# A change to a kernel

A Trainium2 kernel in raw Bass. Each change is traced through the code before it is run; then its result is given, and at the end why.

## The inputs

From the reference program:

~~~python
D_MODEL = 1024
BATCH = 1
SEQ = 256
DEPTH = 2
CHUNK = 64
QBLK = 128
HEAD_DIM = 64
NORM_EPS = 1e-6
A_HEADS = 4
A_QK_WIDTH = A_HEADS * 2 * HEAD_DIM
A_VDIM = 2 * HEAD_DIM
A_WIDTH = A_HEADS * A_VDIM
B_HEADS = 8
B_WIDTH = B_HEADS * HEAD_DIM
C_HEADS = 8
C_KV_HEADS = 2
C_GROUP = C_HEADS // C_KV_HEADS
C_WIDTH = C_HEADS * HEAD_DIM
C_KV_WIDTH = C_KV_HEADS * HEAD_DIM
WINDOW = 128
WIN_CHUNKS = WINDOW // CHUNK
D_HEADS = 8
D_WIDTH = D_HEADS * HEAD_DIM
D_LEFT_CHUNKS = 8
D_BAND = (D_LEFT_CHUNKS + 1) * CHUNK
REL_MAX = 256
REL_SIZE = REL_MAX + CHUNK
EVEN_SPLITS = (A_QK_WIDTH, A_QK_WIDTH, A_WIDTH, A_WIDTH, B_WIDTH, B_WIDTH, B_WIDTH, B_WIDTH, B_HEADS)
ODD_SPLITS = (C_WIDTH, C_KV_WIDTH, C_KV_WIDTH, C_WIDTH, D_WIDTH, D_WIDTH, D_WIDTH, D_WIDTH)
P_EVEN = sum(EVEN_SPLITS)
P_ODD = sum(ODD_SPLITS)
MIX_EVEN = A_WIDTH + B_WIDTH
MIX_ODD = C_WIDTH + D_WIDTH
N_MIXERS = 2
ROPE_THETA = 500000.0
EPS = 1e-6
A_HEADS_2 = 16
A_KV_HEADS = 4
A_HEAD_DIM = 64
B_V = 64
def setup_inputs(seed=0):
    out = dict(first_inputs(seed))
    for name, value in second_inputs(seed + 1).items():
        if name != "x":
            out[name + "_2"] = value
    return out
def setup_inputs(seed=0):
    import zlib
    import numpy as np
    out = dict(_drawn_inputs(seed))
    spreads = {}
    factors = {'a_lambda_k2': 5.091,
     'c_q_norm_g': 2.712,
     'c_sinks': 5.803,
     'd_q_norm_g': 3.039,
     'd_k_norm_g': 3.623,
     'b_q_norm_2': 8.0,
     'b_kv_norm_2': 8.0,
     'final_norm_2': 2.856}
    for name, (base, spread) in spreads.items():
        noise = np.random.default_rng([zlib.crc32(name.encode()), seed]).standard_normal(out[name].shape)
        drawn = base * np.exp(spread * noise) if base else spread * noise
        out[name] = jnp.asarray(drawn.astype(out[name].dtype))
    for name, factor in factors.items():
        out[name] = (out[name] * factor).astype(out[name].dtype)
    return out
~~~

## The kernel

This version passes the check below. Parts that the changes do not touch are left out, as marked.

~~~python
import math
from contextlib import ExitStack
import numpy as np
import concourse.bass as bass
from concourse import mybir
from concourse.alu_op_type import AluOpType as ALU
F32 = mybir.dt.float32
F32R = mybir.dt.float32r
I32 = mybir.dt.int32
ACT = mybir.ActivationFunctionType
AX = mybir.AxisListType
P = 128
SEQ = 256
T = SEQ // P
DM = 1024
KC = DM // P
HD = 64
# ... lines 18 to 21 left out
N_EVEN, N_ODD, N_DSA, N_MLA = 4104, 3328, 2120, 672
Q_LORA, KV_LORA, ROPE = 384, 256, 32
Q_UP, KV_UP = 1536, 2048
FF_BLOCKS = 8
TOPK = 64
BLOCK = 512
# ... lines 28 to 30 left out
R_LAM, R_FB, R_SINK, R_FREQ = 0, 256, 264, 272
ROW_PARAMS = R_FREQ + 24
def weight_units():
    units, first = [], {}
    def columns(stage, matrix, kind, start, end, width, kc=KC, split=1, row=0):
        first.setdefault(stage, len(units))
        for c in range(start, end, width):
            w = min(width, end - c)
            units.append((matrix, kind, row, kc, c, w, [(i * (w // split), w // split) for i in range(split)]))
    for start, end in ((4096, N_EVEN), (0, 512), (512, 1024), (1024, 1536), (2048, 2560), (2560, 3072), (3072, 3584),
                       (1536, 2048), (3584, 4096)):
        columns("even_in", "even_in", "z", start, end, BLOCK)
    columns("even_out", "even_out", "x", 0, DM, BLOCK)
# ... lines 44 to 51 stand in the diff
        for b in range(FF_BLOCKS + 1):
            if b < FF_BLOCKS:
                units.append((f"up{m}", "up", 0, KC, b * BLOCK, BLOCK, [(0, 256), (256, 256)]))
            if b:
                units.append((f"down{m}", "down", 4 * (b - 1), 4, 0, DM, [(0, DM)]))
    mlp(0)
    columns("mla_in_rest", "mla_in", "z", 512, N_MLA, BLOCK)
# ... lines 59 to 64 left out
def program(nc, w, x_in, gain_rows, row_params, positions, rel_band, final_gain, out, upto=99):
    units, first = weight_units()
    mm_after, act_after, dve_after, pair_of = [], [], [], []
    mm = act_n = dve_n = blocks = 0
    block_evacs = []
    for _, kind, _, _, _, _, parts in units:
# ... lines 71 to 84 left out
    def w_view(u):
        matrix, _, row, kc, c, n, _ = units[u]
        return w[matrix][row * P:(row + kc) * P, c:c + n].rearrange("(k p) n -> p k n", p=P)
    ctx = ExitStack()
    with ctx:
        def sb(name, shape, dt=F32):
            return ctx.enter_context(nc.sbuf_tensor(name, shape, dt))
        def sem(name):
            return ctx.enter_context(nc.semaphore(name))
# ... lines 94 to 117 left out
        R_WIDTH = [2, 32, 8, 2, 20, 2, 2, 2, 4, 2, 2, 32, 32]
        ms = [sb(f"ms{i}", [P, n]) for i, n in enumerate(R_WIDTH)]
        rstd = [sb(f"rstd{i}", [P, n]) for i, n in enumerate(R_WIDTH)]
# ... lines 121 to 124 left out
        with both:
            def sa(name, shape, dt=F32):
                return both.enter_context(nc.sbuf_tensor(name, shape, dt))
# ... lines 128 to 141 left out
            wi = sa("wi", [P, T, 8])
# ... lines 143 to 146 left out
        with mlpb:
            def sm(name, shape, dt=F32):
                return mlpb.enter_context(nc.sbuf_tensor(name, shape, dt))
# ... lines 150 to 154 left out
        bank = [ctx.enter_context(nc.psum_tensor(f"bank{i}", [P, BLOCK], F32)) for i in range(8)]
# ... lines 156 to 160 left out
        mm_done, evac_act, evac_dve = sem("mm_done"), sem("evac_act"), sem("evac_dve")
# ... lines 162 to 170 left out
        rstd_ready = [sem(f"rstd_ready{i}") for i in range(13)]
        squares_ready, squares_read = sem("squares_ready"), sem("squares_read")
        act_order, dve_order, pool_order = sem("act_order"), sem("dve_order"), sem("pool_order")
# ... lines 174 to 183 left out
        roped, ki_staged, index_turned, index_ready = sem("roped"), sem("ki_staged"), sem("index_turned"), sem("index_ready")
        logits_done, logits_relu, logits_added = sem("logits_done"), sem("logits_relu"), sem("logits_added")
        mla_roped, kr_staged = sem("mla_roped"), sem("kr_staged")
# ... lines 187 to 191 left out
        for name, (chunks, _, _) in TURNS.items():
            turn_base[name] = n
            n += (chunks + 1) // 2
        X_READY = {"odd": (evac_dve, dve_after[first["even_out"] + 1]), "dsa": (evac_dve, dve_after[first["odd_out"] + 1]),
# ... lines 196 to 200 left out
        z_odd = z[:, 0:T * N_ODD].rearrange("p (t n) -> p t n", t=T)
        z_dsa = z[:, 0:T * N_DSA].rearrange("p (t n) -> p t n", t=T)
        z_mla = tab[:, 0:T * N_MLA].rearrange("p (t n) -> p t n", t=T)
        q_full = z[:, 0:T * Q_UP].rearrange("p (t n) -> p t n", t=T)
# ... lines 205 to 212 left out
        qiT = tab[:, 512:1536].rearrange("p (i q) -> p i q", i=4)
        kiT = tab[:, 1536:1792]
        score = tab[:, 1792:2176]
        rl = tab[:, 2304:3072].rearrange("p (i q) -> p i q", i=2)
# ... lines 217 to 219 left out
        def load_unit(e, u, i=None, per=0):
            matrix, kind, row, kc, c, n, _ = units[u]
# ... lines 222 to 232 left out
            else:
                step = per // 2 if kind == "up" else per
                cols = w[matrix][:, bass.ds(i * (step * n) + c, n)]
                e.dma_start(dst, cols.rearrange("(k p) n -> p k n", p=P)).then_inc(raw_loaded[slot], 16)
        def split_hi(e, u, i=None, per=0):
            if u >= len(units):
                return
            slot, size = u % 2, units[u][3] * units[u][5]
            if i is None:
                e.wait_ge(raw_loaded[slot], 16 * (u // 2 + 1))
                if u >= 2:
                    e.wait_ge(mm_done, mm_after[u - 2])
            else:
                e.wait_ge(raw_loaded[slot], i * (8 * per) + 16 * (u // 2 + 1))
                e.wait_ge(mm_done, i * (mm_after[u - 2 + per] - mm_after[u - 2]) + mm_after[u - 2])
            e.activation(w_hi[slot][:, 0:size], raw[slot][:, 0:size], ACT.Copy).then_inc(hi_split, 1)
        def split_lo_half(e, u, half):
            slot, size = u % 2, units[u][3] * units[u][5] // 2
            cols = slice(half * size, (half + 1) * size)
            e.wait_ge(hi_split, u + 1)
            ins = e.tensor_tensor(w_lo[slot][:, cols], raw[slot][:, cols], w_hi[slot][:, cols].bitcast(F32), ALU.subtract)
            if half:
                ins.then_inc(lo_split, 1)
        def split_lo(e, u, i=None, per=0):
            if u >= len(units):
                return
            slot, size = u % 2, units[u][3] * units[u][5]
            e.wait_ge(hi_split, u + 1 if i is None else i * per + (u + 1))
            e.tensor_tensor(w_lo[slot][:, 0:size], raw[slot][:, 0:size], w_hi[slot][:, 0:size].bitcast(F32),
                            ALU.subtract).then_inc(lo_split, 1)
# ... lines 263 to 276 left out
        def turn_act(e, name):
            chunks, gain, g0 = TURNS[name]
            if X_READY.get(name, (None,))[0] is evac_dve:
                e.wait_ge(mm_done, x_mm_done(name))
            for c in range(chunks):
                if c % 2 == 0:
                    e.wait_ge(turned, turn_base[name] + c // 2 + 1)
                scale = turn_scale(gain, g0 + c)
                ins = e.activation(h_hi[:, c, :], bank[4 + c // 2][:, (c % 2) * SEQ:(c % 2 + 1) * SEQ], ACT.Copy, scale=scale)
                if c % 2 or c == chunks - 1:
                    ins.then_inc(hi_turned, 1)
        def turn_dve(e, name):
            chunks, gain, g0 = TURNS[name]
            for c in range(chunks):
                if c % 2 == 0:
                    e.wait_ge(hi_turned, turn_base[name] + c // 2 + 1)
                scale = turn_scale(gain, g0 + c)
                ins = e.scalar_tensor_tensor(out=h_lo[:, c, :], in0=bank[4 + c // 2][:, (c % 2) * SEQ:(c % 2 + 1) * SEQ],
                                             scalar=scale, in1=h_hi[:, c, :].bitcast(F32), op0=ALU.mult, op1=ALU.subtract)
                if c % 2 or c == chunks - 1:
                    ins.then_inc(lo_turned, 1)
        def wait_turned(e, name):
            e.wait_ge(lo_turned, turn_base[name] + (TURNS[name][0] + 1) // 2)
        def unit_pe(e, u, i=None, per=0, chunk0=0, fresh=None):
            _, kind, _, kc, _, n, parts = units[u]
# ... lines 302 to 305 left out
            for b, (c0, cn) in enumerate(parts):
                j = pair_of[u] + b
                if j >= 2:
                    a, d = block_evacs[j - 2]
                    if i is None:
                        wait_from(e, evac_act, a)
                        wait_from(e, evac_dve, d)
                    else:
                        a1, d1 = block_evacs[j - 2 + per]
                        assert a1 - a in (0, per) and d1 - d == per
                        e.wait_ge(evac_act, i * per + a)
                        e.wait_ge(evac_dve, i * per + d)
                for t in range(T):
                    dst = bank[2 * (j % 2) + t][:, 0:cn]
                    for k in range(kc):
                        if fresh and t == 0 and b == 0:
                            e.wait_ge(lo_turned, turn_base[fresh] + (chunk0 + k) // 2 + 1)
# ... lines 323 to 327 left out
        def unit_eighths_pe(e, u, e0, e1):
            n, j = units[u][5], pair_of[u]
            hi = w_hi[u % 2][:, 0:KC * n].rearrange("p (k n) -> p k n", k=KC)
            lo = w_lo[u % 2][:, 0:KC * n].rearrange("p (k n) -> p k n", k=KC)
            if e0 == 0:
                e.wait_ge(lo_split, u + 1)
                a, d = block_evacs[j - 2]
                wait_from(e, evac_act, a)
                wait_from(e, evac_dve, d)
            for piece in range(e0, e1):
                t = piece // 4
                dst = bank[2 * (j % 2) + t][:, 0:n]
                for k in range(2 * (piece % 4), 2 * (piece % 4) + 2):
                    h, l = h_hi[:, k, t * P:(t + 1) * P], h_lo[:, k, t * P:(t + 1) * P]
                    e.matmul(dst, h, hi[:, k, :], start=(k == 0), stop=False)
                    e.matmul(dst, h, lo[:, k, :], start=False, stop=False)
                    last = e.matmul(dst, l, hi[:, k, :], start=False, stop=(k == KC - 1))
            if e1 == 8:
                last.then_inc(mm_done, 1)
# ... lines 347 to 349 left out
        def unit_z_act(e, u, dst, scale, i=None, per=0):
            for b, (c0, cn) in enumerate(units[u][6]):
                j = pair_of[u] + b
                e.wait_ge(mm_done, mm_value(u, b, i, per))
                c = units[u][4] + c0 if i is None else i * (per * units[u][5]) + (units[u][4] + c0)
                e.activation(dst[:, 0, bass.ds(c, cn)], bank[2 * (j % 2)][:, 0:cn], ACT.Copy, scale=scale).then_inc(evac_act, 1)
        def unit_z_dve(e, u, dst, scale, i=None, per=0):
            for b, (c0, cn) in enumerate(units[u][6]):
                j = pair_of[u] + b
                e.wait_ge(mm_done, mm_value(u, b, i, per))
                c = units[u][4] + c0 if i is None else i * (per * units[u][5]) + (units[u][4] + c0)
                e.tensor_scalar(dst[:, 1, bass.ds(c, cn)], bank[2 * (j % 2) + 1][:, 0:cn], scale, None, ALU.mult).then_inc(evac_dve, 1)
        def unit_x_dve(e, u):
# ... lines 363 to 365 left out
            e.tensor_tensor(x[:, 1, c:c + BLOCK], bank[2 * (j % 2) + 1][:, :], x[:, 1, c:c + BLOCK], ALU.add).then_inc(evac_dve, 1)
        class Order:
            def __init__(self, e, s):
                self.e, self.s, self.n = e, s, 0
            def after(self, ins):
                ins.then_inc(self.s, 1)
                self.n += 1
                self.e.wait_ge(self.s, self.n)
        def x_squares_act(e, r):
            for t in range(T):
                ins = e.activation(mix[:, t, :], x[:, t, :], ACT.Square, scale=DM ** -0.5, accum_out=ms[r][:, t:t + 1])
            ins.then_inc(ms_ready[r], 1)
        def guess_act(e, order, r, count=1):
            n = R_WIDTH[r]
            e.wait_ge(ms_ready[r], count)
            order.after(e.activation(r_log[:, 0:n], ms[r][:, :], ACT.Ln, bias=eps[:, 0:1]))
            e.activation(rstd[r][:, :], r_log[:, 0:n], ACT.Exp, scale=-0.5).then_inc(guess_ready[r], 1)
        def newton_dve(e, order, r, square=None):
            n = R_WIDTH[r]
            y, tmp = rstd[r][:, :], r_tmp[:, 0:n]
            e.wait_ge(guess_ready[r], 1)
            order.after(e.tensor_scalar(ms[r][:, :], ms[r][:, :], EPS, None, ALU.add))
            order.after(e.tensor_tensor(tmp, y, y, ALU.mult))
            order.after(e.tensor_tensor(tmp, tmp, ms[r][:, :], ALU.mult))
            order.after(e.tensor_scalar(tmp, tmp, -0.5, 1.5, ALU.mult, ALU.add))
            if square is None:
                e.tensor_tensor(y, y, tmp, ALU.mult).then_inc(rstd_ready[r], 1)
            else:
                order.after(e.tensor_tensor(y, y, tmp, ALU.mult))
                e.tensor_tensor(square, y, y, ALU.mult).then_inc(rstd_ready[r], 1)
# ... lines 396 to 428 left out
        def qk_evac_mla_act(e, g, p):
# ... lines 430 to 432 left out
            e.activation(qkT[p][0:96, 512:1024], bank[1][0:96, :], ACT.Copy).then_inc(qk_ready, 1)
        def scores_pe(e, g, p, mla=False):
# ... lines 435 to 446 left out
        def row_max_dve(e, g, p, biases, scale=1.0, sink=None):
# ... lines 448 to 459 left out
            if sink is not None:
# ... lines 461 to 465 left out
                e.tensor_tensor(sink_e[p][:, :].rearrange("p (c t) -> p c t", c=2), neg_max[p][:, :].rearrange("p (c t) -> p c t", c=2),
                                sink, ALU.add).then_inc(max_done, 1)
# ... lines 468 to 511 left out
        def inv_sum_dve(e, g, p, sink=False):
            e.wait_ge(probs_done, plus(g, 1))
            wait_from(e, heads_out, plus(g, -1))
            if sink:
                e.tensor_tensor(row_sum[p][:, :], row_sum[p][:, :], sink_e[p][:, :], ALU.add).then_inc(sink_sum, 1)
# ... lines 517 to 571 left out
        SLOTS = {"AB": [(4, 2)] * 4 + [(3, 1)] * 3 + [(4, 0)], "CD": [(3, 1)] * 7 + [(4, 0)]}
        SPLITS = {"AB": {0: 1, 2: 2, 3: 3, 4: 4, 6: 5}, "CD": {0: 1, 2: 2, 4: 3, 6: 4}}
        def slot_pieces(kinds, n, which):
            at = sum(sum(s) for s in SLOTS[kinds][:n]) + (SLOTS[kinds][n][0] if which else 0)
            end, pieces = at + SLOTS[kinds][n][which], []
# ... lines 577 to 589 left out
        def _(sp):
# ... lines 591 to 596 left out
            def stream(u0, count, trips=0, per=2):
                if trips:
                    with sp.Fori(0, trips) as i:
                        for j in range(per):
                            load_unit(sp, u0 + j, i, per)
                else:
                    for j in range(count):
                        load_unit(sp, u0 + j)
            stream(2, first["even_out"] + 2 - 2)
            if upto >= 2:
                stream(first["odd_in"], 2)
                sp.wait_ge(max_done, PAIRS["B"] + 4)
                sp.dma_start(tab[:, 2048:4096], rel_band.rearrange("p h j -> p (h j)")).then_inc(band_loaded, 16)
                stream(first["odd_in"] + 2, 8)
# ... lines 611 to 618 stand in the diff
                u = first[f"mlp{m}"]
                stream(u + 1, 12, trips=3, per=4)
                stream(u + 13, 3)
                if m == 0:
                    stream(u + 16, 1)
                    if upto >= 5:
                        stream(first["mla_in"], first["mlp1"] + 1 - first["mla_in"])
# ... lines 626 to 631 left out
            else:
                sp.wait_ge(*X_READY[{1: "odd", 2: "dsa", 3: "mlp0", 4: "mla", 5: "mlp1"}[upto]])
# ... lines 634 to 637 left out
        def _(pool):
# ... lines 639 to 662 left out
            def stage_static(kinds):
                for kind, i, g in static_pairs(kinds):
                    q, rq, k, rk = static_pair(kind, i)
                    if i == 0:
                        pool.wait_ge(rstd_ready[STATS[kind]], 1)
# ... lines 668 to 670 left out
            def gate_first(v, gate_unit, g0, heads_done, count, gain=None):
                th, gt = v[:, :, 0:512], v[:, :, g0:g0 + 512]
                pool.wait_ge(tanh_first, count)
                pool.wait_ge(evac_dve, dve_after[gate_unit])
                order.after(pool.tensor_scalar(th, th, 1.0, None, ALU.add))
                order.after(pool.tensor_tensor(th, th, gt, ALU.mult))
                if gain is not None:
                    heads = th.rearrange("p t (h d) -> p t h d", h=4)
                    pool.wait_ge(rstd_ready[gain], 1)
# ... lines 680 to 698 left out
            pool.tensor_tensor(bias_d[:, :, :], bias_d[:, :, :], chunked[:, :].unsqueeze(1).to_broadcast([P, 8, SEQ]),
                               ALU.add).then_inc(tables, 1)
# ... lines 701 to 704 left out
            pool.wait_ge(roped, 1)
            pool.wait_ge(qk_turned, PAIRS["S"])
            pool.tensor_copy(staging(ks[0]), z_dsa[:, :, 2048:2112].unsqueeze(2).to_broadcast([P, T, 2, HD])).then_inc(ki_staged, 1)
            pool.wait_ge(index_turned, 1)
            pool.wait_ge(roped, 2)
            def stage_sparse(g, p, i):
                stage_wait_pool(pool, g)
                pool.tensor_copy(staging(qs[p]), heads2(z_dsa, i * HD, 512))
                pool.tensor_copy(staging(ks[p]), heads2(z_dsa, (i >> 2) * HD + 1024, P)).then_inc(staged, 1)
# ... lines 714 to 718 left out
            pool.wait_ge(mla_roped, 1)
            for p in range(2):
                kbuf = ks_mla[p].rearrange("p (c t d) -> p c t d", c=2, t=T)
# ... lines 722 to 727 stand in the diff
                    dst = buf.rearrange("p (c t d) -> p c t d", c=2, t=T)[:, :, :, 0:n]
                    src = full[:, :, bass.ds(i * (2 * step), 2 * step)].rearrange("p t (c s) -> p c t s", c=2)[:, :, :, 0:n]
                    last = pool.tensor_copy(dst, src)
# ... lines 731 to 735 left out
        def _(pe):
            pe.wait_ge(consts, 1)
            pe.wait_ge(rows_loaded, 16)
            pe.transpose(bank[0][:, 0:GAIN_ROWS], mix[0:GAIN_ROWS, 0, 0:P], ident[0:GAIN_ROWS, 0:GAIN_ROWS]).then_inc(gains_turned, 1)
            pe.wait_ge(x_loaded, 16)
            turn_pe(pe, "even", x)
            def project(u0, count, trips=0, chunk0=0, fresh=None):
                if trips:
                    with pe.Fori(0, trips) as i:
                        for j in range(2):
                            unit_pe(pe, u0 + j, i, 2, chunk0)
                else:
                    for j in range(count):
                        unit_pe(pe, u0 + j, chunk0=chunk0, fresh=None if j else fresh)
# ... lines 750 to 818 left out
            unit_pe(pe, first["odd_in"], fresh="odd")
            unit_pe(pe, first["odd_in"] + 1)
            unit_pe(pe, first["odd_in"] + 2)
            static_attention("CD")
            unit_pe(pe, first["odd_out"], fresh="odd_mix")
            unit_pe(pe, first["odd_out"] + 1)
# ... lines 825 to 832 stand in the diff
                    pe.transpose(bank[4 + i // 2][:, (i % 2) * SEQ + t * P:(i % 2) * SEQ + (t + 1) * P],
                                 z_dsa[:, t, 1536 + P * i:1536 + P * (i + 1)], ident[:, :])
            pe.wait_ge(ki_staged, 1)
# ... lines 836 to 849 stand in the diff
                turn(pe, first_pair, 0)
                turn(pe, first_pair + 1, 1)
                scores_pe(pe, first_pair, 0, mla)
                def step(g, p, value_before, scores=True, turns=True):
                    if scores:
                        scores_pe(pe, plus(g, 1), 1 - p, mla)
# ... lines 856 to 874 left out
            def mlp(m):
# ... lines 876 to 896 left out
                def down(v, b, i=None, begins=False, ends=False):
# ... lines 898 to 903 left out
                    for c in range(4):
                        for t in range(T):
                            uh, ul = u_hi[b % 2][:, c, t * P:(t + 1) * P], u_lo[b % 2][:, c, t * P:(t + 1) * P]
                            for half in range(2):
                                dst = bank[4 + 2 * t + half][:, :]
                                cols = slice(half * BLOCK, (half + 1) * BLOCK)
# ... lines 910 to 933 left out
            pe.wait_ge(evac_act, act_after[u - 1])
            pe.wait_ge(evac_dve, dve_after[u - 1])
# ... lines 936 to 948 left out
        def _(act):
# ... lines 950 to 964 left out
            def project(u0, count, dst, scale, trips=0):
                if trips:
                    with act.Fori(0, trips) as i:
                        for j in range(2):
                            split_hi(act, u0 + j + 1, i, 2)
                            unit_z_act(act, u0 + j, dst, scale, i, 2)
                else:
                    for j in range(count):
                        split_hi(act, u0 + j + 1)
                        unit_z_act(act, u0 + j, dst, scale)
# ... lines 975 to 980 stand in the diff
                qk_evac_act(act, pairs[0][2], 0, scales(pairs[0][0]))
                for n, (kind, i, g) in enumerate(pairs):
                    if n in SPLITS[kinds]:
                        split_hi(act, FIRST_FILL[kinds] + SPLITS[kinds][n])
# ... lines 985 to 996 left out
            def squares_act(v, c0, n, unit, at):
                act.wait_ge(evac_act, act_after[unit])
                act.wait_ge(evac_dve, dve_after[unit])
                act.activation(mix[:, :, at:at + n], v[:, :, c0:c0 + n], ACT.Square, scale=HD ** -0.5).then_inc(squares_ready, 1)
            def tanh_act(kinds, half):
# ... lines 1002 to 1004 left out
                act.wait_ge(evac_act, act_after[unit])
                act.wait_ge(evac_dve, dve_after[unit])
# ... lines 1007 to 1029 left out
            act.wait_ge(rstd_ready[0], 1)
# ... lines 1031 to 1038 left out
            guess_act(act, order, 1)
            project(3, 1, z_even, rstd[0][:, 0:1])
            act.wait_ge(gains_ready, 2)
            act.wait_ge(consts, 3)
            static_attention("AB", lambda kind: g_qk[:, "ABCD".index(kind):"ABCD".index(kind) + 1])
            turn_act(act, "even_mix")
# ... lines 1045 to 1056 stand in the diff
            static_attention("CD", lambda kind: g_qk[:, "ABCD".index(kind):"ABCD".index(kind) + 1])
            turn_act(act, "odd_mix")
# ... lines 1059 to 1080 stand in the diff
                evac(first_pair + 1, 1)
                probs_act(act, first_pair, 0, scale)
                def step(g, p, turns=True, probs=True):
                    pt_evac_act(act, g, p)
# ... lines 1085 to 1098 left out
            def mlp(m):
                r, u = (6, 9)[m], first[f"mlp{m}"]
                turn_act(act, f"mlp{m}")
                act.wait_ge(*X_READY[f"mlp{m}"])
                x_squares_act(act, r)
                guess_act(act, order, r)
                def up(v, b, i=None):
                    split_hi(act, v + 1, i, 4)
                    for j in range(2):
                        act.wait_ge(mm_done, mm_value(v, j, i, 4))
                        act.activation(relu[j][:, :], bank[2 * (b % 2) + j][:, :], ACT.Relu).then_inc(relu_done, 1)
# ... lines 1110 to 1119 left out
                with act.Fori(0, 2) as i:
                    up(u + 5, 3, i)
                    split_hi(act, u + 7, i, 4)
                    up(u + 7, 4, i)
                    split_hi(act, u + 9, i, 4)
                up(u + 13, 7)
                split_hi(act, u + 15)
                split_hi(act, u + 16)
# ... lines 1128 to 1142 stand in the diff
                ins = act.activation(mix[:, t, Q_LORA:640], z_mla[:, t, Q_LORA:640], ACT.Square, scale=KV_LORA ** -0.5,
                                     accum_out=ms[8][:, 2 + t:3 + t])
# ... lines 1145 to 1151 stand in the diff
            project_x(first["mla_out"])
            if upto < 6:
                return
            mlp(1)
            act.wait_ge(*X_READY["final"])
            x_squares_act(act, 10)
            guess_act(act, order, 10)
        @block.vector
        def _(dve):
# ... lines 1161 to 1164 left out
            for t in range(T):
                ins = dve.tensor_scalar(angle[:, t, :], rowp[:, R_FREQ:R_FREQ + 24], pos[:, t:t + 1], None, ALU.mult)
# ... lines 1167 to 1180 left out
            dve.tensor_scalar(turns[:, :, :], turns[:, :, :], math.pi / 2, None, ALU.add).then_inc(trig_in, 1)
            for j in range(2):
                ins = dve.tensor_tensor_reduce(r_tmp[:, 0:HD], rowp[:, R_LAM + 128 * j:R_LAM + 128 * j + HD],
# ... lines 1184 to 1187 left out
            ins.then_inc(lam_in, 1)
            dve.wait_ge(gains_turned, 1)
            dve.tensor_copy(gcols[:, :], bank[0][:, 0:GAIN_ROWS]).then_inc(gains_ready, 1)
            dve.wait_ge(gains_ready, 1)
            dve.tensor_scalar(g_mix[:, 0:4], gcols[:, G_SUB:G_SUB + 1].to_broadcast([P, 4]), 0.5 * (1.0 - LAM_INIT), None, ALU.mult)
            for j in range(4):
                ins = dve.tensor_scalar(g_qk[:, j:j + 1], gcols[:, G_HEAD + 2 * j:G_HEAD + 2 * j + 1],
                                        gcols[:, G_HEAD + 2 * j + 1:G_HEAD + 2 * j + 2], HD ** -0.5, ALU.mult, ALU.mult)
            ins.then_inc(gains_ready, 1)
# ... lines 1197 to 1201 left out
            dve.tensor_scalar(lam4[:, 2:4], lam_diff[:, 0:1].to_broadcast([P, 2]), -LAM_INIT, None, ALU.add).then_inc(lam_ready, 1)
            newton_dve(dve, order, 0)
            def project(u0, count, dst, scale, trips=0):
                if trips:
                    with dve.Fori(0, trips) as i:
                        for j in range(2):
                            split_lo(dve, u0 + j + 1, i, 2)
                            unit_z_dve(dve, u0 + j, dst, scale, i, 2)
                else:
                    for j in range(count):
                        split_lo(dve, u0 + j + 1)
                        unit_z_dve(dve, u0 + j, dst, scale)
            def project_x(u0):
# ... lines 1215 to 1220 stand in the diff
                    sink = None
                    if kind == "C":
                        sink = rowp[:, R_SINK + i:R_SINK + i + 5:4].unsqueeze(2).to_broadcast([P, 2, T])
                    row_max_dve(dve, g, g % 2, static_biases(kind, i), sink=sink)
                def difference(i, g):
# ... lines 1226 to 1229 left out
                    for t, cols in ((1, slice(0, 256)), (0, slice(256, 384))):
                        ins = dve.tensor_scalar(sc[p][1][:, cols], sc[p][1][:, cols], inv_sum[p][:, 2 + t:3 + t], None, ALU.mult)
                    order.after(ins)
                    for t, cols in ((1, slice(0, 256)), (0, slice(256, 384))):
                        ins = dve.scalar_tensor_tensor(out=sc[p][0][:, cols], in0=sc[p][0][:, cols], scalar=inv_sum[p][:, t:t + 1],
                                                       in1=sc[p][1][:, cols], op0=ALU.mult, op1=ALU.add)
                    ins.then_inc(diff_done, 1)
# ... lines 1237 to 1286 left out
            def beside_dve(kinds, n, late):
                at = (kinds, n, late)
                if at == ("AB", 2, 0):
                    group_sums(11, 0, mix[:, :, 512:1024], 8, HD, 3).then_inc(squares_read, 1)
                if at == ("AB", 2, 1):
                    group_sums(11, 8, mix[:, :, 512:1024], 8, HD, 4).then_inc(ms_ready[11], 1)
# ... lines 1293 to 1298 left out
                if at == ("CD", 0, 1):
                    group_sums(12, 0, mix[:, :, 512:1024], 8, HD, 7).then_inc(squares_read, 1)
                if at == ("CD", 1, 1):
                    group_sums(12, 8, mix[:, :, 512:1024], 8, HD, 8).then_inc(ms_ready[12], 1)
# ... lines 1303 to 1305 left out
            dve.wait_ge(evac_act, act_after[0])
            dve.wait_ge(evac_dve, dve_after[0])
# ... lines 1308 to 1314 left out
            for s in range(T):
                ins = dve.tensor_scalar(qkT[s][:, :].rearrange("p (h m) -> p h m", h=8),
                                        logf[:, 3, s, :].unsqueeze(2).to_broadcast([P, 8, P]), -1.0, None, ALU.mult)
            ins.then_inc(forget_ready, 1)
# ... lines 1319 to 1321 left out
            dve.tensor_copy(cum[:, :, :], bank[4][:, 0:16].rearrange("p (t h) -> p t h", t=T)).then_inc(cum_ready, 1)
            dve.wait_ge(cum_ready, 1)
            project(2, 1, z_even, rstd[0][:, 1:2])
            group_sums(1, 8, mix[:, :, 512:1024], 8, HD, 2).then_inc(ms_ready[1], 1)
# ... lines 1326 to 1329 left out
            for h in range(8):
# ... lines 1331 to 1333 left out
                ins = dve.scalar_tensor_tensor(out=bias_b[:, h, 256:384], in0=b[:, 0:P], scalar=cum[:, 0, h:h + 1],
                                               in1=causal[:, P:], op0=ALU.add, op1=ALU.add)
            ins.then_inc(bias_ready, 1)
            unit_z_dve(dve, 3, z_even, rstd[0][:, 1:2])
            dve.wait_ge(lam_ready, 1)
            static_attention("AB")
            turn_dve(dve, "even_mix")
# ... lines 1341 to 1350 stand in the diff
            unit_z_dve(dve, first["odd_in"] + 2, z_odd, rstd[3][:, 1:2])
            dve.wait_ge(tables, 9)
            static_attention("CD")
            turn_dve(dve, "odd_mix")
# ... lines 1355 to 1365 stand in the diff
                    heads = v.shape[2]
                    cos = cosine[:, :, f0:f0 + half].unsqueeze(2).to_broadcast([P, T, heads, half])
                    sin = sine[:, :, f0:f0 + half].unsqueeze(2).to_broadcast([P, T, heads, half])
                    a, b = v[:, :, :, 0:half], v[:, :, :, half:2 * half]
                    n = T * heads * half
                    flat = mix[:, :, :].rearrange("p t n -> p (t n)")
                    tmp = [flat[:, at + n * m:at + n * (m + 1)].rearrange("p (t h d) -> p t h d", t=T, h=heads) for m in range(4)]
                    dve.tensor_tensor(tmp[0], a, cos, ALU.mult)
                    dve.tensor_tensor(tmp[1], b, sin, ALU.mult)
                    dve.tensor_tensor(tmp[2], b, cos, ALU.mult)
                    last = dve.tensor_tensor(tmp[3], a, sin, ALU.mult)
                    parts.append((a, b, tmp))
                order.after(last)
                for a, b, tmp in parts:
# ... lines 1380 to 1409 stand in the diff
                for t, cols in halves:
# ... lines 1411 to 1416 stand in the diff
                    if maxima:
                        row_max_dve(dve, plus(g, 1), 1 - p, biases, scale)
                    pt_evac_dve(dve, g, p)
# ... lines 1420 to 1439 left out
            def mlp(m):
# ... lines 1441 to 1469 left out
                dve.wait_ge(rstd_ready[r], 1)
                for t in range(T):
                    for half in range(2):
                        cols = slice(half * BLOCK, (half + 1) * BLOCK)
                        ins = dve.scalar_tensor_tensor(out=x[:, t, cols], in0=bank[4 + 2 * t + half][:, :],
                                                       scalar=rstd_sq[m][:, t:t + 1], in1=x[:, t, cols], op0=ALU.mult, op1=ALU.add)
                ins.then_inc(x_ready, 1)
# ... lines 1477 to 1501 stand in the diff
            if upto < 6:
                return
            mlp(1)
            newton_dve(dve, order, 10)
            dve.wait_ge(rstd_ready[10], 1)
# ... lines 1507 to 1523 left out
        for which in ("q", "k"):
# ... lines 1525 to 1541 left out
~~~

## The check

Each version is built for the chip and then run in the instruction-level simulator with its race detector on. The run must end, and the outputs must be finite and agree with the reference within bounds. A version can fail by a data race, a semaphore race, a deadlock, NaN or inf, wrong values, a read of memory that it has not written, or a refusal by the build. The simulator fills memory that was never written with NaN and refuses most reads of bytes that still belong to an earlier tile. The race detector takes semaphore waits and drains, with what follows from them, as order. Queue order serves between TensorE's matmuls and transposes, except in the row-tile case below; on another engine it does not order a compute instruction's write after an earlier compute instruction's read, whatever the distance. It also counts as data races, when nothing orders them, two engines on one PSUM bank and 32-partition quadrant, reads included; two matmuls from different row tiles of one tiling mode into one bank and quadrant; and two Pool instructions in which different Q7 cores both read or both write the same 16 partitions, the cores being counted from each operand's start partition. A wait on an engine's compute instruction covers its earlier compute instructions. Most reads of SBUF or PSUM bytes last written under another tensor's name are refused, padding included.

## Change 1, to the kernel above

~~~diff
--- before.py
+++ after.py
@@ -44,8 +44,8 @@
     for start, end in ((512, 768), (0, 512), (1280, 1792), (1792, 2304), (2304, 2816), (768, 1280), (2816, 3328)):
         columns("odd_in", "odd_in", "z", start, end, BLOCK)
     columns("odd_out", "odd_out", "x", 0, DM, BLOCK)
-    columns("dsa_in_rest", "dsa_in", "z", 2048, N_DSA, BLOCK)
-    columns("dsa_in", "dsa_in", "z", 0, 2048, BLOCK)
+    for start, end in ((2048, N_DSA), (1536, 2048), (1024, 1536), (0, 512), (512, 1024)):
+        columns("dsa_in", "dsa_in", "z", start, end, BLOCK)
     columns("dsa_out", "dsa_out", "x", 0, DM, BLOCK)
     def mlp(m):
         first[f"mlp{m}"] = len(units)
@@ -611,8 +611,7 @@
             elif upto == 1:
                 stream(first["odd_in"], 1)
             if upto >= 3:
-                stream(first["dsa_in"], 4, trips=2)
-                stream(first["dsa_out"], 3)
+                stream(first["dsa_in"] + 1, 7)
             for m, done in ((0, 4), (1, 6)):
                 if upto < done:
                     break
@@ -722,6 +721,8 @@
                 for c in range(2):
                     ins = pool.tensor_copy(kbuf[:, c, :, HD:96], z_mla[:, :, 640:672])
             ins.then_inc(kr_staged, 1)
+            pool.wait_ge(evac_act, act_after[first["kv_up"]])
+            pool.wait_ge(evac_dve, dve_after[first["kv_up"]])
             def stage_latent(g, p, i):
                 stage_wait_pool(pool, g)
                 for buf, full, step, n in ((qs_mla[p], q_full, 96, 96), (ks_mla[p], kv_full, 128, 64)):
@@ -825,8 +826,10 @@
             if upto < 3:
                 return
             turn_x(pe, "dsa")
-            project(first["dsa_in_rest"], 1, fresh="dsa")
-            project(first["dsa_in"], 4, trips=2)
+            u = first["dsa_in"]
+            project(u, 1, fresh="dsa")
+            project(u + 1, 1)
+            unit_eighths_pe(pe, u + 2, 0, 4)
             pe.wait_ge(roped, 1)
             for i in range(4):
                 for t in range(T):
@@ -836,14 +839,21 @@
             for t in range(T):
                 last = pe.transpose(bank[6][:, t * P:(t + 1) * P], ks[0][:, t * P:(t + 1) * P], ident[:, :])
             last.then_inc(index_turned, 1)
+            unit_eighths_pe(pe, u + 2, 4, 8)
+            def logits(heads):
+                for h in heads:
+                    if h >= 4:
+                        pe.wait_ge(logits_relu, h - 3)
+                    q = qiT[(h % 2) * HD:(h % 2 + 1) * HD, h // 2, :]
+                    k = kiT[(h % 2) * HD:(h % 2 + 1) * HD, :]
+                    pe.matmul(bank[4 + h % 4][:, 0:256], q[:, P:2 * P], k, start=True, stop=True)
+                    pe.matmul(bank[4 + h % 4][:, 256:384], q[:, 0:P], k[:, 0:P], start=True, stop=True).then_inc(logits_done, 1)
             pe.wait_ge(index_ready, 1)
-            for h in range(8):
-                if h >= 4:
-                    pe.wait_ge(logits_relu, h - 3)
-                q = qiT[(h % 2) * HD:(h % 2 + 1) * HD, h // 2, :]
-                k = kiT[(h % 2) * HD:(h % 2 + 1) * HD, :]
-                pe.matmul(bank[h % 4][:, 0:256], q[:, P:2 * P], k, start=True, stop=True)
-                pe.matmul(bank[h % 4][:, 256:384], q[:, 0:P], k[:, 0:P], start=True, stop=True).then_inc(logits_done, 1)
+            logits(range(4))
+            unit_eighths_pe(pe, u + 3, 0, 3)
+            logits(range(4, 8))
+            unit_eighths_pe(pe, u + 3, 3, 8)
+            project(u + 4, 1)
             pe.wait_ge(logits_relu, 8)
             def looped_attention(first_pair, value, mla):
                 turn = turn_qk_mla_pe if mla else turn_qk_pe
@@ -975,6 +985,14 @@
             def project_x(u0):
                 for j in range(2):
                     split_hi(act, u0 + j + 1)
+            def first_unit(name, r, u, dst):
+                turn_act(act, name)
+                split_hi(act, u + 1)
+                act.wait_ge(*X_READY[name])
+                x_squares_act(act, r)
+                guess_act(act, order, r)
+                act.wait_ge(rstd_ready[r], 1)
+                unit_z_act(act, u, dst, rstd[r][:, 0:1])
             def static_attention(kinds, scales):
                 pairs = static_pairs(kinds)
                 dst, r = (z_even, 0) if kinds == "AB" else (z_odd, 3)
@@ -1045,12 +1063,8 @@
             project_x(first["even_out"])
             if upto < 2:
                 return
-            turn_act(act, "odd")
-            act.wait_ge(*X_READY["odd"])
-            x_squares_act(act, 3)
-            guess_act(act, order, 3)
-            act.wait_ge(rstd_ready[3], 1)
-            project(first["odd_in"], 2, z_odd, rstd[3][:, 0:1])
+            first_unit("odd", 3, first["odd_in"], z_odd)
+            project(first["odd_in"] + 1, 1, z_odd, rstd[3][:, 0:1])
             squares_act(z_odd, 0, 640, first["odd_in"] + 1, 0)
             guess_act(act, order, 4)
             project(first["odd_in"] + 2, 1, z_odd, rstd[3][:, 0:1])
@@ -1059,22 +1073,26 @@
             project_x(first["odd_out"])
             if upto < 3:
                 return
-            turn_act(act, "dsa")
-            act.wait_ge(*X_READY["dsa"])
-            x_squares_act(act, 5)
-            guess_act(act, order, 5)
-            act.wait_ge(rstd_ready[5], 1)
-            project(first["dsa_in_rest"], 1, z_dsa, rstd[5][:, 0:1])
-            project(first["dsa_in"], 4, z_dsa, rstd[5][:, 0:1], trips=2)
+            u = first["dsa_in"]
+            first_unit("dsa", 5, u, z_dsa)
+            project(u + 1, 1, z_dsa, rstd[5][:, 0:1])
             act.wait_ge(index_turned, 1)
             act.activation(qiT[:, 0:2, :], bank[4][:, :].rearrange("p (i q) -> p i q", i=2), ACT.Copy)
             act.activation(qiT[:, 2:4, :], bank[5][:, :].rearrange("p (i q) -> p i q", i=2), ACT.Copy)
             act.activation(kiT, bank[6][:, 0:256], ACT.Copy).then_inc(index_ready, 1)
-            for h in range(8):
-                act.wait_ge(logits_done, h + 1)
-                if h >= 2:
-                    act.wait_ge(logits_added, h - 1)
-                act.activation(rl[:, h % 2, :], bank[h % 4][:, 0:384], ACT.Relu).then_inc(logits_relu, 1)
+            def logits(heads):
+                for h in heads:
+                    act.wait_ge(logits_done, h + 1)
+                    if h >= 2:
+                        act.wait_ge(logits_added, h - 1)
+                    act.activation(rl[:, h % 2, :], bank[4 + h % 4][:, 0:384], ACT.Relu).then_inc(logits_relu, 1)
+            split_hi(act, u + 3)
+            unit_z_act(act, u + 2, z_dsa, rstd[5][:, 0:1])
+            logits(range(4))
+            split_hi(act, u + 4)
+            logits(range(4, 8))
+            unit_z_act(act, u + 3, z_dsa, rstd[5][:, 0:1])
+            project(u + 4, 1, z_dsa, rstd[5][:, 0:1])
             def looped_attention(first_pair, mla, scale):
                 evac = (lambda g, p: qk_evac_mla_act(act, g, p)) if mla else (lambda g, p: qk_evac_act(act, g, p, HD ** -0.5))
                 evac(first_pair, 0)
@@ -1128,15 +1146,12 @@
             mlp(0)
             if upto < 5:
                 return
-            turn_act(act, "mla")
-            act.wait_ge(*X_READY["mla"])
-            x_squares_act(act, 7)
-            guess_act(act, order, 7)
-            act.wait_ge(rstd_ready[7], 1)
-            project(first["mla_in_rest"], 2, z_mla, rstd[7][:, 0:1])
+            first_unit("mla", 7, first["mla_in_rest"], z_mla)
+            project(first["mla_in"], 1, z_mla, rstd[7][:, 0:1])
             act.wait_ge(evac_dve, dve_after[first["q_up"] - 1])
             act.wait_ge(evac_act, act_after[first["q_up"] - 1])
             turn_act(act, "latent")
+            split_hi(act, first["q_up"] + 1)
             for t in range(T):
                 act.activation(mix[:, t, 0:Q_LORA], z_mla[:, t, 0:Q_LORA], ACT.Square, scale=Q_LORA ** -0.5,
                                accum_out=ms[8][:, t:t + 1])
@@ -1145,7 +1160,8 @@
             ins.then_inc(ms_ready[8], 1)
             guess_act(act, order, 8)
             act.wait_ge(rstd_ready[8], 1)
-            project(first["q_up"], 2, q_full, rstd[8][:, 0:1])
+            unit_z_act(act, first["q_up"], q_full, rstd[8][:, 0:1])
+            project(first["q_up"] + 1, 1, q_full, rstd[8][:, 0:1])
             project(first["kv_up"], 1, kv_full, rstd[8][:, 2:3])
             looped_attention(PAIRS["L"], True, 96 ** -0.5)
             turn_act(act, "mla_mix")
@@ -1215,6 +1231,12 @@
                 for j in range(2):
                     split_lo(dve, u0 + j + 1)
                     unit_x_dve(dve, u0 + j)
+            def first_unit(name, r, u, dst):
+                turn_dve(dve, name)
+                split_lo(dve, u + 1)
+                newton_dve(dve, order, r)
+                dve.wait_ge(rstd_ready[r], 1)
+                unit_z_dve(dve, u, dst, rstd[r][:, 1:2])
             def static_attention(kinds):
                 pairs = static_pairs(kinds)
                 def maxima(kind, i, g):
@@ -1341,10 +1363,8 @@
             project_x(first["even_out"])
             if upto < 2:
                 return
-            turn_dve(dve, "odd")
-            newton_dve(dve, order, 3)
-            dve.wait_ge(rstd_ready[3], 1)
-            project(first["odd_in"], 2, z_odd, rstd[3][:, 1:2])
+            first_unit("odd", 3, first["odd_in"], z_odd)
+            project(first["odd_in"] + 1, 1, z_odd, rstd[3][:, 1:2])
             group_sums(4, 0, mix[:, :, 0:640], 10, HD, 6).then_inc(ms_ready[4], 1)
             split_lo(dve, first["odd_in"] + 3)
             newton_dve(dve, order, 4)
@@ -1355,11 +1375,9 @@
             project_x(first["odd_out"])
             if upto < 3:
                 return
-            turn_dve(dve, "dsa")
-            newton_dve(dve, order, 5)
-            dve.wait_ge(rstd_ready[5], 1)
-            project(first["dsa_in_rest"], 1, z_dsa, rstd[5][:, 1:2])
-            project(first["dsa_in"], 4, z_dsa, rstd[5][:, 1:2], trips=2)
+            u = first["dsa_in"]
+            first_unit("dsa", 5, u, z_dsa)
+            project(u + 1, 1, z_dsa, rstd[5][:, 1:2])
             def rope(groups):
                 parts = []
                 for v, f0, half, at in groups:
@@ -1380,30 +1398,44 @@
                     dve.tensor_tensor(a, tmp[0], tmp[1], ALU.subtract)
                     last = dve.tensor_tensor(b, tmp[2], tmp[3], ALU.add)
                 return last
-            dve.wait_ge(evac_act, act_after[first["dsa_out"] - 1])
-            dve.wait_ge(evac_dve, dve_after[first["dsa_out"] - 1])
             dve.wait_ge(trig_ready, 1)
+            def evacuated(u):
+                dve.wait_ge(evac_act, act_after[u])
+                dve.wait_ge(evac_dve, dve_after[u])
             def rotated(v, lo, hi, width, at, rot):
                 return v[:, :, lo:hi].rearrange("p t (h d) -> p t h d", d=width)[:, :, :, at:at + rot]
+            evacuated(u + 1)
             rope([(rotated(z_dsa, 1536, 2112, HD, 0, 16), 0, 8, 0)]).then_inc(roped, 1)
-            dve.tensor_scalar(wi[:, :, :], z_dsa[:, :, 2112:2120], (8 ** -0.5) * (HD ** -0.5), None, ALU.mult)
-            rope([(rotated(z_dsa, 0, 1280, HD, 0, 16), 0, 8, 576)]).then_inc(roped, 1)
+            order.after(dve.tensor_scalar(wi[:, :, :], z_dsa[:, :, 2112:2120], (8 ** -0.5) * (HD ** -0.5), None, ALU.mult))
+            split_lo(dve, u + 3)
+            unit_z_dve(dve, u + 2, z_dsa, rstd[5][:, 1:2])
             halves = ((1, slice(0, 256)), (0, slice(256, 384)))
-            for h in range(8):
-                dve.wait_ge(logits_relu, h + 1)
-                for t, cols in halves:
-                    if h == 0:
-                        ins = dve.tensor_scalar(score[:, cols], rl[:, 0, cols], wi[:, t, 0:1], None, ALU.mult)
-                    else:
-                        ins = dve.scalar_tensor_tensor(out=score[:, cols], in0=rl[:, h % 2, cols], scalar=wi[:, t, h:h + 1],
-                                                       in1=score[:, cols], op0=ALU.mult, op1=ALU.add)
-                ins.then_inc(logits_added, 1)
-                dve.wait_ge(logits_added, h + 1)
+            def logits(heads):
+                for h in heads:
+                    dve.wait_ge(logits_relu, h + 1)
+                    for t, cols in halves:
+                        if h == 0:
+                            ins = dve.tensor_scalar(score[:, cols], rl[:, 0, cols], wi[:, t, 0:1], None, ALU.mult)
+                        else:
+                            ins = dve.scalar_tensor_tensor(out=score[:, cols], in0=rl[:, h % 2, cols], scalar=wi[:, t, h:h + 1],
+                                                           in1=score[:, cols], op0=ALU.mult, op1=ALU.add)
+                    ins.then_inc(logits_added, 1)
+                    dve.wait_ge(logits_added, h + 1)
+            logits(range(4))
+            split_lo(dve, u + 4)
+            logits(range(4, 8))
             for t, cols in halves:
                 ins = dve.scalar_tensor_tensor(out=score[:, cols], in0=chunked[:, SEQ - (cols.stop - cols.start):],
                                                scalar=HIDDEN / MASKED, in1=score[:, cols], op0=ALU.mult, op1=ALU.add)
             order.after(ins)
-            for _ in range(TOPK // 8):
+            for taken in range(TOPK // 8):
+                if taken == 2:
+                    evacuated(u + 2)
+                    rope([(rotated(z_dsa, 1024, 1280, HD, 0, 16), 0, 8, 576)])
+                if taken == 5:
+                    unit_z_dve(dve, u + 3, z_dsa, rstd[5][:, 1:2])
+                    evacuated(u + 3)
+                    rope([(rotated(z_dsa, 0, 512, HD, 0, 16), 0, 8, 832)])
                 for t, cols in halves:
                     ins = dve.max(best[:, t, :], score[:, cols])
                 order.after(ins)
@@ -1411,6 +1443,9 @@
                     ins = dve.match_replace(score[:, cols], best[:, t, :], score[:, cols], TAKEN)
                 order.after(ins)
             order.after(dve.tensor_scalar(bias_s, score, (HIDDEN + TAKEN) / 2, MASKED, ALU.is_gt, ALU.mult))
+            project(u + 4, 1, z_dsa, rstd[5][:, 1:2])
+            evacuated(u + 4)
+            rope([(rotated(z_dsa, 512, 1024, HD, 0, 16), 0, 8, 1344)]).then_inc(roped, 1)
             def looped_attention(first_pair, biases, scale, dst):
                 row_max_dve(dve, first_pair, 0, biases, scale)
                 def step(g, p, dst_before, maxima=True):
@@ -1477,25 +1512,24 @@
             mlp(0)
             if upto < 5:
                 return
-            turn_dve(dve, "mla")
-            newton_dve(dve, order, 7)
-            dve.wait_ge(rstd_ready[7], 1)
-            project(first["mla_in_rest"], 2, z_mla, rstd[7][:, 1:2])
+            first_unit("mla", 7, first["mla_in_rest"], z_mla)
+            project(first["mla_in"], 1, z_mla, rstd[7][:, 1:2])
             turn_dve(dve, "latent")
+            u = first["q_up"]
+            split_lo(dve, u + 1)
             newton_dve(dve, order, 8)
             dve.wait_ge(rstd_ready[8], 1)
-            project(first["q_up"], 2, q_full, rstd[8][:, 1:2])
+            evacuated(first["mla_in_rest"])
+            order.after(rope([(rotated(z_mla, 640, 672, 32, 0, 32), 8, 16, 1024)]))
+            unit_z_dve(dve, u, q_full, rstd[8][:, 1:2])
+            q_rope = rotated(q_full, 0, Q_UP, 96, 64, 32)
+            split_lo(dve, u + 2)
+            evacuated(u)
+            rope([(q_rope[:, :, 0:8, :], 8, 16, 0)])
+            unit_z_dve(dve, u + 1, q_full, rstd[8][:, 1:2])
+            evacuated(u + 1)
+            rope([(q_rope[:, :, 8:16, :], 8, 16, 1024)]).then_inc(mla_roped, 1)
             project(first["kv_up"], 1, kv_full, rstd[8][:, 3:4])
-            dve.wait_ge(evac_act, act_after[first["kv_up"]])
-            dve.wait_ge(evac_dve, dve_after[first["kv_up"]])
-            rope([(rotated(z_mla, 640, 672, 32, 0, 32), 8, 16, 0)])
-            dve.wait_ge(dve_order, order.n)
-            q_rope = rotated(q_full, 0, Q_UP, 96, 64, 32)
-            for hh in range(2):
-                last = rope([(q_rope[:, :, 4 * m + 8 * hh:4 * m + 8 * hh + 4, :], 8, 16, 256 + 512 * m) for m in range(2)])
-                if hh == 0:
-                    order.after(last)
-            last.then_inc(mla_roped, 1)
             looped_attention(PAIRS["L"], [(chunked[:, :], chunked[:, P:])] * 2, 96 ** -0.5, latent_out)
             turn_dve(dve, "mla_mix")
             project_x(first["mla_out"])
~~~

### Trace

1. The hunks in order.
- Units: the dsa columns become five units of one stage, (2048,2120), (1536,2048), (1024,1536), (0,512), (512,1024). The key `dsa_in_rest` goes.
- SP: `stream(first["dsa_in"] + 1, 7)` replaces a loop and a stream of 3.
- Pool: waits for the `kv_up` evacuations after `kr_staged`.
- PE: units u+2 and u+3 are cut into eighths around the transposes and logits; logits move to banks 4 to 7.
- ACT: `first_unit` splits u+1 before the squares, for odd, dsa and mla. Logits and unit evacuations interleave, and `q_up+1` is split early.
- DVE: `first_unit`; four dsa ropes with `mix` temporaries at 0, 576, 832 and 1344, two of them inside the top-k loop; mla ropes before `kv_up`, at 1024, 0 and 1024.

2. Weight stream. Seven odd_in units and two odd_out units put `dsa_in` at odd_in+9. `stream(first["odd_in"] + 2, 8)` loads odd_in+2 to odd_in+9, so it includes dsa unit u. The new stream loads u+1 to u+7: four dsa units, two dsa_out, and the first of mlp0. The mlp stream starts at its u+1. Nothing is missing or loaded twice, and the unit count stays at five, so parities and later loop constants do not move.

3. Split order. ACT: `project_x` of odd_out splits u; then u+1 (`first_unit`), u+2 (`project(u+1)`), u+3, u+4, and u+5 in `project(u+4)`. DVE has the same sequence. Can a split overwrite weights in use? `split_hi` waits `mm_done` for u-2, and `split_lo` waits `hi_split`, which follows from it. For mla: mla_in, q_up, q_up+1, q_up+2 = kv_up, then kv_up+1, on both engines. For odd: odd_in+1, then odd_in+2. The counts agree.

4. Deadlock walk in dsa. PE runs u and u+1. Pieces 0 to 3 of u+2 need `lo_split` u+3, which DVE gives in `project(u+1)`, and the evacuation of u, which is done. PE then waits `roped` 1. DVE reaches it after `evacuated(u + 1)`, which needs only u+1's matmuls. Pool stages `ki` and PE transposes. ACT waits `index_turned`, copies, and raises `index_ready`. ACT then splits u+3, needing u+1's matmuls, and evacuates u+2, whose second half PE issues before it waits for `index_ready`. Nothing circular.

5. Second half of the walk. PE does logits 0 to 3, then needs `lo_split` u+4; DVE issues `split_lo(dve, u + 3)` before its logits. PE logit h=4 waits `logits_relu` 1; ACT relu h=2 waits `logits_added` 1; DVE adds head 0 after evacuating u+2. ACT's `split_hi(act, u + 4)` waits for u+2's matmuls, already issued. DVE's `split_lo(dve, u + 4)` waits for it, and ACT gets there after relu 3, which needs `logits_added` 2. Last, h=7 waits `logits_relu` 4 on PE and `logits_added` 6 on ACT. PE then finishes u+3, and u+4 needs the evacuation of u+2 and `split_lo(dve, u + 4)`. At taken 5 DVE evacuates u+3; ACT evacuates it after its eight relus. This closes.

6. PSUM. Do logits meet a unit's bank? Units use `2 * (j % 2) + t`, 0 to 3; logits use 4 to 7. Bank 7 last held the dsa turn; PE's fresh unit waited for all of `lo_turned`, which follows ACT's and DVE's reads. Banks 4, 5 and 6 are copied by ACT before `index_ready`. Reuse by h=4 to 7 waits `logits_relu` h-3. Row tiles: h and h+4 share parity, so each bank sees one row tile among the logits. The full-height transposes before them are separated by `index_ready`.

7. Does interleaving spoil an accumulation? Pieces of u+3: 0 to 2 cover k 0 to 5 of t=0, then logits, then piece 3 has k=6,7. The Trainium skill's PSUM page states that `first_mm` clears the bits of its own 2 KiB bank only; logits start in banks 4 to 7. For u+2 the cut falls between t=0 and t=1. Partial sums survive, and `mm_done` rises once, at `e1 == 8`.

8. Attention after the logits. May it overwrite banks 0 to 3 before u+3 and u+4 are read? The first turn needs staged q/k; Pool stages after `roped` 2, which DVE raises after `evacuated(u + 4)`, covering both evacuation counts. Banks 4 to 7 are guarded by `logits_relu` 8. This is closed to the extent that the turn waits for `staged`, in a left-out helper.

9. Rope temporaries in dsa, n = 2·heads·8. Nine heads: 4·144 = 576, range 0–576. Four heads: 256, range 576–832. Eight heads: 512, ranges 832–1344 and 1344–1856. All are disjoint and inside 2048. ACT's squares wrote `mix` before `rstd_ready[5]`. In-place writes of a and b come after `order.after(last)`. Each rope matches its unit: 1024–1280 in u+2, 0–512 in u+3, 512–1024 in u+4.

10. Does the removed second rope take an order away from `wi`? `order.after(dve.tensor_scalar(wi...))` supplies it. Inside the top-k loop each step ends in `order.after`, and the ropes touch only z, `mix` and the cosine and sine tables; `score` is in `tab` 1792–2176. `bias_s` is made before the last rope; its view is in left-out lines, though attention fills `mix` while reading the bias, so the two should not share bytes.

11. Semaphore `roped`: one DVE increment after rope 1, one after rope 4; the middle ropes have none. Pool's second wait therefore covers all q and k columns. V columns 1280–1536 are covered by `evacuated(u + 2)`.

12. MLA. The loops evacuate `q_up` in two units of 1536 columns, 768 = 8 heads of 96 each, so `q_rope[:, :, 0:8, :]` lies wholly in unit 0. n = 2·8·16 = 256, 4n = 1024: ranges 0–1024 and 1024–2048. The kr rope uses 1024–1152; the outer `order.after(rope(...))` completes it before the range is reused. ACT's latent squares in `mix` precede `rstd_ready[8]`, which DVE waits for. Kr columns 640–672 are clear of the latent turn's five chunks, 0–640.

13. MLA order. `mla_roped` now comes before `kv_up`. Who protects Pool's read of `kv_full`? The two added waits on `first["kv_up"]`, before any `stage_latent`. Pool's kr copy into `ks_mla` runs earlier than before; where `ks_mla` lies is left out. DVE's `split_lo(dve, u + 2)` needs ACT's split in `project(q_up+1)`, which needs q_up's matmuls only. PE's q_up+1 blocks wait for q_up's evacuations, issued before the q rope. No cycle.

14. `first_unit` for odd and mla: `split_lo` needs `split_hi`, which stands after `turn_act` and before the squares; the previous stage's matmuls it waits for are already needed by x. Newton follows unchanged.

15. Weighing. No fault found in the printed lines. The riskiest new access is Pool's `kv_full` read after the early `mla_roped`, closed by `pool.wait_ge(evac_dve, dve_after[first["kv_up"]])` and its ACT twin. Residual risk lies in hidden aliases such as `ks_mla`. The forecast is a pass.

Verdict before the run: it passes the check (chance of passing: 82 in 100).

### Result

The version passed the check.

## Why change 1 passed

A near version failed with a data race:

~~~text
RaceCondition: Single-core race (core 0)
READ(wi) without proper synchronization with prior op WRITE(wi) which is DVE instruction #429, but this READ is only synchronized with DVE instructions through #428.
Prior Instruction I-7053 : DVE TensorScalarPtr out=[dt.float32@wi_set:[[16, 128], [1, 16]]] in=[dt.float32@z_set+2112:[[8208, 128], [2120, 2], [1, 8]], 0.04419417382415922] op0=AluOpType.mult reverse0=False op1=AluOpType.bypass reverse1=False apply_transpose=False is_tensor_scalar_addr=False is_scalar_tensor_tensor=False is_tensor_tensor_scan=False negate_second_output=False 
[cut]
~~~

From that version to this one:

~~~diff
--- before.py
+++ after.py
@@ -1407,5 +1407,5 @@
             evacuated(u + 1)
             rope([(rotated(z_dsa, 1536, 2112, HD, 0, 16), 0, 8, 0)]).then_inc(roped, 1)
-            dve.tensor_scalar(wi[:, :, :], z_dsa[:, :, 2112:2120], (8 ** -0.5) * (HD ** -0.5), None, ALU.mult)
+            order.after(dve.tensor_scalar(wi[:, :, :], z_dsa[:, :, 2112:2120], (8 ** -0.5) * (HD ** -0.5), None, ALU.mult))
             split_lo(dve, u + 3)
             unit_z_dve(dve, u + 2, z_dsa, rstd[5][:, 1:2])
~~~

The weak point is `wi`, written by DVE and read by DVE as the pointer scalar of the logits. In the old kernel a second rope stood between them. Its `order.after(last)` waited on later DVE compute instructions, and a wait on an engine's compute instruction covers its earlier compute instructions, so `wi` was complete.

The change moves the other ropes into the top-k loop or after it. What remains before the first read of `wi` (`wi[:, t, 0:1]`) is the `hi_split` wait of `split_lo(dve, u + 3)`, the `mm_done` wait of `unit_z_dve` for u+2, and `logits_relu`. On the DVE side these reach back, through PE, ACT and Pool, no further than `roped` 1, which the last instruction of the first rope raises. `wi` is issued just after it. PE waits for the later `lo_split` of `split_lo(dve, u + 3)` only after logits 0 to 3, so that gives no earlier cover.

The near version's message fits exactly: `WRITE(wi)` is DVE #429, and the read is synchronized only through #428. Here `order.after(...)` increments `dve_order` on the `wi` write and waits for it. The deciding rule comes from the check and the message. The Trainium skill's VectorE page agrees: DRAIN does not make a same-engine read-after-write safe, and a semaphore or one intervening DVE op removed the stale read it measured.

The trace in hindsight. The forecast was right. Step 10 decided it: it asked what replaced the order lost with the second rope and quoted the `order.after` around the `wi` write. It did not trace that `roped` 1 stops one instruction short, and step 15 named the `kv_full` read as riskiest instead. Step 8 rested on a left-out helper, step 10 on the unseen place of `bias_s`, step 12 on the unseen unit width of `q_up`, and step 13 on the unseen place of `ks_mla`. The pass settles these doubts for the simulator only; the chip was not run.

To carry over. When a block is moved away from between a DVE write and a later DVE read, list the waits that left with it and check that a remaining wait names an instruction at or after the write. A chain starting at the instruction just before the write does not cover it.
